# A change to a kernel

A Trainium2 kernel in raw Bass. Each change is traced through the code before it is run; then its result is given, and at the end why.

## The inputs

From the reference program:

~~~python
D_MODEL = 1024
BATCH = 1
SEQ = 512
DEPTH = 1
POOL_WIDTH = D_MODEL // 2
POOL_WINDOWS = (2, 4, 8, 16)
N_POOL_GROUPS = len(POOL_WINDOWS)
POOL_GROUP = POOL_WIDTH // N_POOL_GROUPS
N_HEADS = 8
HEAD_DIM = 64
ATTN_WIDTH = N_HEADS * HEAD_DIM
MOBA_BLOCK = 256
MOBA_TOPK = 3
Q_CHUNK = 32
D_FF = 4 * D_MODEL
N_BRANCHES = 2
IN_WIDTH = POOL_WIDTH + 3 * ATTN_WIDTH + N_BRANCHES * D_MODEL
EPS = 1e-6
NEG = -1e30
CHUNK = 64
D_CONV = D_MODEL
CONV_WIDTH = 31
SSM_EXPAND = 2
D_INNER = SSM_EXPAND * D_MODEL
N_SSM_HEADS = D_INNER // HEAD_DIM
D_STATE = 128
N_GROUPS = 4
SSM_CONV_WIDTH = 4
D_XBC = D_INNER + 2 * N_GROUPS * D_STATE
D_FF_2 = ((8 * D_MODEL // 3 + 255) // 256) * 256
IN_COLS = 2 * D_CONV + D_INNER + D_XBC + N_SSM_HEADS + 2 * D_MODEL
NORM_EPS = 1e-6
LN_EPS = 1e-5
_drawn_inputs = setup_inputs
def setup_inputs(seed=0):
    out = dict(first_inputs(seed))
    for name, value in second_inputs(seed + 1).items():
        if name != "x":
            out[name + "_2"] = value
    return out
def setup_inputs(seed=0):
    import zlib
    import numpy as np
    out = dict(_drawn_inputs(seed))
    spreads = {}
    factors = {'norm_mix_pre': 2.92,
     'b_gate': 8.0,
     'pool_scale': 3.743,
     'norm_mix_post': 3.606,
     'norm_mlp_pre': 4.129,
     'norm_mlp_post': 12.375,
     'b_ada_mix_2': 8.0,
     'norm_mix_w_2': 3.515,
     'conv_dw_b_2': 42.42,
     'conv_ln_w_2': 24.13,
     'conv_ln_b_2': 200.0,
     'ssm_conv_b_2': 59.146,
     'd_skip_2': 200.0,
     'ssm_norm_w_2': 18.254,
     'b_ada_ffn_2': 24.077,
     'norm_ffn_w_2': 8.0}
    for name, (base, spread) in spreads.items():
        noise = np.random.default_rng([zlib.crc32(name.encode()), seed]).standard_normal(out[name].shape)
        drawn = base * np.exp(spread * noise) if base else spread * noise
        out[name] = __import__('jax').numpy.asarray(drawn.astype(out[name].dtype))
    for name, factor in factors.items():
        out[name] = (out[name] * factor).astype(out[name].dtype)
    return out
~~~

## The kernel

This version passes the check below. Parts that the changes do not touch are left out, as marked.

~~~python
from contextlib import ExitStack
import numpy as np
import concourse.bass as bass
from concourse import mybir
F32 = mybir.dt.float32
F32R = mybir.dt.float32r
ACT = mybir.ActivationFunctionType
ALU = mybir.AluOpType
AX = mybir.AxisListType
P = 128
S = 512
D = 1024
KC = D // P
# ... lines 14 to 20 left out
GROUPS = 4
GH = 8
SSM_HEADS = GROUPS * GH
# ... lines 24 to 27 left out
ADA_PIECES = 8
ADA_LATE = 3
ADA_COLS = 12 * P
# ... lines 31 to 39 left out
P_GATE = P_GRP + 8 * GROUPS
# ... lines 41 to 52 left out
T_GATE = T_GRP + 16 * GROUPS
# ... lines 54 to 58 left out
T_END = T_FFN + FFN_GROUPS * (2 * FC + 8)
G_CONV_W, G_CONV_B = 0, 2 * CONV_TAPS
G_SSM_W = G_CONV_B + 2
G_SSM_B = G_SSM_W + 6 * SSM_TAPS
G_D = G_SSM_B + 6
GCOLS = G_D + 4
COLS = {}
def _cols():
    at = 0
# ... lines 68 to 79 stand in the diff
    B_USE_SSM = B_USE_CONV + KC
    B_USE_WOUT = B_USE_SSM + KC
    with ExitStack() as ctx:
        def sb(name, shape, dt=F32):
            return ctx.enter_context(nc.sbuf_tensor(name, shape, dt))
        def sem(name):
            return ctx.enter_context(nc.semaphore(name))
        gemm_bank = [ctx.enter_context(nc.psum_tensor(f"gemm_bank{b}", [P, S], F32)) for b in range(4)]
        aux = [ctx.enter_context(nc.psum_tensor(f"aux_bank{b}", [P, S], F32)) for b in range(4)]
# ... lines 89 to 95 left out
        CHUNK = S * 4
        b_at = nc.sbuf_base
        scratch = sb("scratch", [P, 16, S])
        b_hi = nc.alloc_sbuf_tensor_at("b_hi", [P, KC, S], F32R, offset=b_at)
        b_lo = nc.alloc_sbuf_tensor_at("b_lo", [P, KC, S], F32R, offset=b_at + KC * CHUNK)
        b_raw = scratch[:, KC:2 * KC, :]
        arena_at = nc.sbuf_base
        arena = sb("arena", [P, 32, S])
# ... lines 104 to 110 stand in the diff
        g_ssm = arena[:, 0:8, :]
        ssm_out = arena[:, 16:24, :]
        ffn_t = [arena[:, 22 + s, :] for s in range(2)]
        ffn_raw = [arena[:, 24 + s, :] for s in range(2)]
        x_dt = scratch[:, 2:6, :]
        state = scratch[:, 6:9, :]
        cb = scratch[:, 9, :]
        b_t = scratch[:, 10, :]
# ... lines 119 to 121 left out
        ln_sq = scratch[:, 0:8, :]
        u_buf = scratch[:, 12:14, :]
        gates = arena[:, 0:16, :]
        y = arena[:, 0:8, :]
        pool_x = arena[:, 16:20, :]
        probs = [arena[:, 20:24, :], scratch[:, 4:8, :]]
        probs_t = [arena[:, 24:28, :], scratch[:, 12:16, :]]
        y_attn = arena[:, 20:28, :]
        q_s = arena[:, 28, :]
        k_s = arena[:, 29, :]
        v_s = arena[:, 30, :]
        v_n = arena[:, 31, :]
        win = [arena[:, 28, :], arena[:, 29, :]]
# ... lines 135 to 137 left out
        first_sq = arena[:, 0:8, :]
        seg_pair = scratch[:, 14:16, :]
        ln_sum = b_n
# ... lines 141 to 143 left out
        dt_e, dt_s, dt_q = [scratch[:, 2, c * P:(c + 1) * P] for c in range(3)]
        dt_r, dt_p = [aux[3][:, c * P:(c + 1) * P] for c in range(1, 3)]
        da_t = scratch[:, 3, 0:P]
        cum = sb("cum", [SSM_HEADS, S])
        cum_t = sb("cum_t", [P, QT * SSM_HEADS])
        dt_t = sb("dt_t", [P, QT * SSM_HEADS])
        win_t = sb("win_t", [P, QT * SSM_HEADS])
        dec_t = sb("dec_t", [P, QT * SSM_HEADS])
# ... lines 152 to 158 stand in the diff
        h_sum = sb("h_sum", [P, QT])
        new_part = sb("new_part", [P, QT])
        new_sum = aux[3][:, 0:QT]
        rinv2 = sb("rinv2", [P, QT])
        one_gain2 = sb("one_gain2", [P, 2])
        group_inv = sb("group_inv", [P, GROUPS * QT])
        group_root = sb("group_root", [P, GROUPS * QT])
        sq = sb("sq", [P, 2, S])
# ... lines 167 to 180 left out
        cols = sb("cols", [P, NCOL])
# ... lines 182 to 184 left out
        ones = sb("ones", [P, P])
# ... lines 186 to 197 left out
        tile_done = sem("tile_done")
# ... lines 199 to 210 left out
        sum_done = sem("sum_done")
# ... lines 212 to 236 left out
        m_ready = sem("m_ready")
        ysq_ready = sem("ysq_ready")
        sq_sum_step = sem("sq_sum_step")
        relu_ready = sem("relu_ready")
        act_step = sem("act_step")
        y_step = sem("y_step")
        post_step = sem("post_step")
        h_ready = sem("h_ready")
# ... lines 245 to 253 stand in the diff
        da_ready = sem("da_ready")
        abs_ready = sem("abs_ready")
        exp_dt_ready = sem("exp_dt_ready")
        dt_step = sem("dt_step")
        cum_step = sem("cum_step")
        cum_stored = sem("cum_stored")
        row_loaded = [sem(f"row_loaded{s}") for s in range(3)]
        dtt_done = sem("dtt_done")
# ... lines 262 to 297 left out
        yz_ready = sem("yz_ready")
        u_sum_step = sem("u_sum_step")
        ln_sum_step = sem("ln_sum_step")
        ln_low_step = sem("ln_low_step")
# ... lines 302 to 304 left out
        ln_raw = sem("ln_raw")
# ... lines 306 to 320 left out
        def col(name, k):
            c = COLS[name] + k
            return cols[:, c:c + 1] if isinstance(c, int) else cols[:, bass.ds(c, 1)]
# ... lines 324 to 328 left out
        def chunk(t, k):
            if isinstance(k, int):
# ... lines 331 to 335 left out
        def add_squares(engine, q, chunks=range(1, KC - 1)):
            signal, base = added[q > 0], 6 * max(q - 1, 0)
            for k in chunks:
# ... lines 339 to 341 left out
                engine.tensor_tensor(sq_acc, sq_acc, sq[:, k % 2, :], ALU.add).then_inc(signal, 1)
        @block.sync
        def _(sp):
            sp.dma_start(cols[:, 0:KC], cols_in[:, 0:KC]).then_inc(gain_loaded, 16)
            for c in range(FIRST_PIECES):
                loaded = w_part_loaded[c] if c < FIRST_PIECES - 1 else w_loaded[0]
                sp.dma_start(raw[0][:, first_piece(c)], w_in[0][:, first_piece(c)]).then_inc(loaded, 16)
                sp.dma_start(h[:, 2 * c:2 * c + 2, :], x_in[:, 2 * c:2 * c + 2, :]).then_inc(x_loaded[c], 16)
            sp.dma_start(raw[1][:, :], w_in[1]).then_inc(w_loaded[1], 16)
            sp.dma_start(cols[:, KC:NCOL], cols_in[:, KC:NCOL]).then_inc(params_loaded, 16)
            sp.dma_start(poolw[:, :, :], poolw_in).then_inc(poolw_loaded, 16)
            with sp.Fori(1, P_END // 2) as i:
                for s in range(2):
                    sp.wait_ge(w_lo_ready, 2 * i + s - 1)
                    sp.dma_start(raw[s][:, :], w_in[bass.ds(2 * i + s, 1)].rearrange("a p n -> (a p) n")) \
                        .then_inc(w_loaded[s], 16)
            if P_END % 2:
                sp.wait_ge(w_lo_ready, P_END - 2)
                sp.dma_start(raw[0][:, :], w_in[P_END - 1]).then_inc(w_loaded[0], 16)
            for k in range(KC):
                sp.wait_ge(out_raw, k + 1)
                sp.dma_start(out[:, k, :], arena[:, k, :]).then_inc(out_done, 16)
            sp.wait_ge(out_done, 16 * KC)
        @block.gpsimd
        def _(pool):
            pool.memset(ones[:, :], 1.0).then_inc(const_step, 1)
            pool.wait_ge(const_step, 1)
            pool.affine_select(out=ident[:, :], in_=ones[:, :], compare_op=ALU.is_equal, fill=0.0, base=0,
# ... lines 370 to 377 left out
            pool.affine_select(out=causal[:, :], in_=ones[:, :], compare_op=ALU.is_ge, fill=0.0, base=0,
# ... lines 379 to 387 left out
            def panels_of(at, until):
                with pool.Fori(at, until) as i:
# ... lines 390 to 401 left out
            for k in range(KC):
                pool.wait_ge(post_step, KC + k + 1)
                pool.tensor_tensor(h[:, k, :], h[:, k, :], step3[k % 3], ALU.add).then_inc(h_ready, 1)
            panels_of(P_DT // 2 + 1, P_CONV // 2)
            low_parts(P_CONV // 2, 0)
            for k in range(1, 4):
                pool.wait_ge(sq_ready, SQ_LN + k + 1)
                if k >= 2:
                    pool.wait_ge(ln_low_step, k - 1)
                pool.tensor_tensor(ln_sq[:, 0, :], ln_sq[:, 0, :], ln_sq[:, k, :], ALU.add).then_inc(ln_low_step, 1)
# ... lines 412 to 416 left out
        def _(pe):
# ... lines 418 to 473 left out
            def sums(q):
                pe.wait_ge(added[q], KC - 1)
                for j in range(QT):
                    mm = pe.matmul(aux[0][:, j:j + 1], sq_acc[:, j * P:(j + 1) * P], ones[:, 0:1],
                                   start=(j == 0), stop=(j == QT - 1), skip_group_check=True)
                mm.then_inc(sum_done, 1)
            def spread(n):
                pe.wait_ge(rinv_ready, n + 1)
                for j in range(QT):
                    mm = pe.matmul(aux[1][:, j * P:(j + 1) * P], rinv[:, j:j + 1].to_broadcast([P, P]), ident[:, :],
# ... lines 484 to 514 left out
            def first_sums():
                pe.wait_ge(sq_ready, KC)
                pe.wait_ge(added[0], 6)
                for n, of in enumerate((first_sq[:, 5, :], sq_acc)):
                    for j in range(QT):
                        mm = pe.matmul(aux[0][:, j:j + 1], of[:, j * P:(j + 1) * P], ones[:, 0:1],
                                       start=(n == 0 and j == 0), stop=(n == 1 and j == QT - 1),
                                       skip_group_check=True)
                mm.then_inc(sum_done, 1)
# ... lines 524 to 619 left out
            def sums_of_sum(steps, squares_made=None):
# ... lines 621 to 625 left out
                for n, of in enumerate(parts):
                    for j in range(QT):
                        mm = pe.matmul(aux[0][:, j:j + 1], of[:, j * P:(j + 1) * P], ones[:, 0:1],
                                       start=(n == 0 and j == 0), stop=(n == len(parts) - 1 and j == QT - 1),
                                       skip_group_check=True)
                mm.then_inc(sum_done, 1)
# ... lines 632 to 636 left out
            def mlp(i, first):
# ... lines 638 to 640 left out
                    sums(1)
                tile_high(i, P_MLP + 1, T_MLP + 2, 8, 16, wide(2), a_hi, a_lo, first=True)
                if first:
                    spread(2)
                tile_low(i, P_MLP + 1, T_MLP + 2, 8, wide(2), a_hi, first=True)
                for j in range(3, 8):
                    tile(i, P_MLP + j // 2, T_MLP + j, 8, 16, wide(j), a_hi, a_lo, first=j % 2 == 0)
                tile_pair([(i, P_MLP + 4, T_MLP + 8 + j, 8, 16, wide(j)) for j in range(2)], b_hi, b_lo,
# ... lines 649 to 663 stand in the diff
                pe.wait_ge(cross_step, 2 * (KC - 2) + 1)
                for n, of in ((0, sq_sum), (1, gained_sum), (2, cross_sum)):
                    for j in range(QT):
                        mm = pe.matmul(aux[0][:, 3 * j + n:3 * j + n + 1], of[:, j * P:(j + 1) * P], ones[:, 0:1],
                                       start=(n == 0 and j == 0), stop=False, skip_group_check=True)
                mm.then_inc(early_sums, 1)
            def sums_of_last():
                pe.wait_ge(cross_step, 2 * (KC - 2) + 2)
                for j in range(QT):
                    pe.matmul(aux[0][:, 3 * j + 2:3 * j + 3], cross[:, j * P:(j + 1) * P], ones[:, 0:1],
# ... lines 674 to 678 left out
                mm.then_inc(sum_done, 2)
# ... lines 680 to 688 left out
            for j in range(QT):
                mm = pe.matmul(aux[2][:, j * P:(j + 1) * P], rinv2[:, j:j + 1].to_broadcast([P, P]), ident[:, :],
# ... lines 691 to 726 left out
            def turn_steps():
# ... lines 728 to 733 left out
                pe.matmul(aux[3][:, 0:SSM_HEADS], neg_exp_a[:, 0:1].to_broadcast([SSM_HEADS, P]), ident_h,
                          start=True, stop=True).then_inc(dtt_done, 1)
            def running_sums():
                pe.wait_ge(da_ready, 1)
                pe.matmul(aux[2][:, 0:P], causal[:, :], da_t, start=True, stop=True)
                pe.matmul(aux[2][:, P:2 * P], ones[:, :], da_t, start=True, stop=True)
# ... lines 740 to 834 left out
            with pe.Fori(1, GROUPS) as i:
                ssm_group(i, False)
            def gate_tile(j, thirds=(0, 1, 2)):
                blocks = [(2 * k + j % 2, k) for k in range(KC)]
                if 0 in thirds:
                    tile_high(0, P_GATE + j // 2, T_GATE + j, 0, 0, blocks, a_hi, a_lo, first=j % 2 == 0,
                              of=slice(0, KC // 2))
                if 1 in thirds:
                    high_products((T_GATE + j) % 4, (P_GATE + j // 2) % 2, blocks, a_hi, a_lo, of=slice(KC // 2, KC))
                if 2 in thirds:
                    tile_low(0, P_GATE + j // 2, T_GATE + j, 0, blocks, a_hi, first=j % 2 == 0)
            def token_sums(parts, signal):
                for n, of in enumerate(parts):
                    for j in range(QT):
                        mm = pe.matmul(aux[0][:, j:j + 1], of[:, j * P:(j + 1) * P], ones[:, 0:1],
                                       start=(n == 0 and j == 0), stop=(n == len(parts) - 1 and j == QT - 1),
                                       skip_group_check=True)
                mm.then_inc(signal, 1)
            gate_tile(0)
            pe.wait_ge(u_sum_step, KC)
# ... lines 855 to 867 stand in the diff
                              low_weights_first)
                    return
                for j in range(2):
                    tile(0, p, t + j, 0, 0, wide(j), hi, lo, first=j == 0)
            def group_sum(m):
                pe.wait_ge(group_step, 3 * m + 3)
                if m == 0:
                    pe.wait_ge(root_ready, 6)
                for j in range(QT):
                    mm = pe.matmul(aux[0][:, 4 * m + j:4 * m + j + 1], y_sq[0][:, j * P:(j + 1) * P], ones[:, 0:1],
# ... lines 878 to 884 left out
            for m in range(2):
# ... lines 886 to 891 left out
                if m == 0:
                    pe.wait_ge(ginv_ready, 1)
                    for q in (2, 3):
                        for j in range(QT):
                            mm = pe.matmul(aux[q][:, j * P:(j + 1) * P],
                                           group_inv[:, 4 * q + j:4 * q + j + 1].to_broadcast([P, P]), ident[:, :],
# ... lines 898 to 901 left out
            for q in (0, 1):
                for j in range(QT):
                    mm = pe.matmul(aux[q][:, j * P:(j + 1) * P],
                                   group_inv[:, 4 * q + j:4 * q + j + 1].to_broadcast([P, P]), ident[:, :],
# ... lines 906 to 939 left out
        def _(act):
# ... lines 941 to 962 left out
            def roots(n, sem_, value, e=0):
                act.wait_ge(sem_, value)
                act.activation(root[:, :], aux[0][:, 0:QT], ACT.Sqrt, bias=eps[:, e:e + 1], scale=1.0 / D) \
                    .then_inc(root_ready, 1)
            def load_ada(piece, slot):
                act.dma_start(ada_w[slot], ada_in[bass.ds(piece, 1)].rearrange("a p n -> (a p) n")) \
# ... lines 969 to 987 left out
            roots(0, sum_done, 1)
            with act.Fori(0, PAIRS) as i:
# ... lines 990 to 1003 left out
                round_weights(i, P_PAIR + 3, 4, 4, 8)
                exps(3)
                act.wait_ge(t_done, 9 * i + 1)
                act.activation(v_n, aux[2][:, :], ACT.Copy).then_inc(t_read, 1)
                for n in range(GH):
                    turned(n)
                    if n == 3:
                        round_weights(i, P_PAIR + 4, 4, 6, 8)
# ... lines 1012 to 1017 stand in the diff
                for k in (8 + m, m):
                    act.activation(gates[:, k, :], gates[:, k, :], ACT.Sigmoid, bias=col("b_gate", k)) \
                        .then_inc(gate_ready, 1)
                act.wait_ge(tile_done, T_BRANCH + m + 1)
                act.activation(y_attn[:, m, :], gemm_bank[m % 4][:, :], ACT.Copy).then_inc(bank_free[m % 4], 1)
                if m % 4 == 3:
                    round_weights(0, P_BRANCH + 2 + m // 4, 0, T_BRANCH + m + 1, 0)
            for g4 in range(4):
                act.wait_ge(einsum_done, g4 + 1)
                act.activation(b_hi[:, 4 + g4, :], aux[g4][:, :], ACT.Identity, scale=col("pool_scale", g4)) \
                    .then_inc(b_hi_ready, 1)
            for m in range(KC):
                act.wait_ge(m_ready, m + 1)
# ... lines 1031 to 1038 stand in the diff
                    act.wait_ge(tile_done, T_WOUT + 4 * i + j + 1)
                    act.wait_ge(sq_sum_step, 4 * i + max(j, 1))
                    act.activation(sq[:, j % 2, :], gemm_bank[(T_WOUT + j) % 4][:, :], ACT.Square).then_inc(ysq_ready, 1)
                    act.activation(chunk(y, 4 * i + j), gemm_bank[(T_WOUT + j) % 4][:, :], ACT.Copy) \
                        .then_inc(bank_free[(T_WOUT + j) % 4], 1)
                    if 4 * i + j in (1, 3, 5):
                        round_weights(i, P_WOUT + 2 + j // 2, 2, T_WOUT + j + 1, 4)
            roots(1, sum_done, 2)
            round_weights(0, P_MLP + 1, 0, T_MLP, 0)
            squares(1, "norm_mlp_pre")
            roots(2, sum_done, 3)
# ... lines 1050 to 1052 left out
            def next_ada(i, n):
                act.wait_ge(ada_used, ADA_PIECES * i + n)
                load_ada(ADA_PIECES * i + n + 1, (n + 1) % 2)
            def mlp(i, first, last):
# ... lines 1057 to 1069 left out
                if not last and not first:
                    next_ada(i, ADA_PIECES)
                for j in range(8):
                    t = T_MLP + 8 + j
                    if first and j <= ADA_LATE:
                        next_ada(0, ADA_PIECES - ADA_LATE + j)
# ... lines 1076 to 1090 left out
            act.wait_ge(sum_done, 4)
            act.activation(root[:, :], aux[0][:, 0:3 * QT].rearrange("p (j n) -> p j n", n=3)[:, :, 0], ACT.Sqrt,
                           bias=eps[:, 0:1], scale=1.0 / D).then_inc(root_ready, 1)
            act.wait_ge(new_step, 5)
            act.activation(root[:, :], new_sum, ACT.Sqrt, bias=eps[:, 0:1], scale=1.0 / D).then_inc(root_ready, 1)
# ... lines 1096 to 1100 left out
            act.wait_ge(mod_ready, MLP_GROUPS)
            operand_shifted(2, 0)
            act.activation(neg_exp_a[:, :], cols[0:SSM_HEADS, COLS["a_log"]:COLS["a_log"] + 1], ACT.Exp) \
# ... lines 1104 to 1107 left out
            act.activation(dt_x, gemm_bank[T_DT % 4][0:2 * SSM_HEADS, :], ACT.Identity,
                           bias=cols[0:2 * SSM_HEADS, COLS["dt_bias"]:COLS["dt_bias"] + 1]).then_inc(bank_free[T_DT % 4], 1)
# ... lines 1110 to 1121 left out
            def ssm_group(i, first):
# ... lines 1123 to 1129 left out
                def load_rows(k):
                    heads = cum_dram[bass.ds(GH * i + 2 * k, 2), :] if not first else cum_dram[2 * k:2 * k + 2, :]
                    act.dma_start(row_pair[k % 3][:, :, :], heads.unsqueeze(0).to_broadcast([P, 2, S])) \
# ... lines 1133 to 1155 left out
                def c4_end(n):
                    j = 4 + n
                    act.wait_ge(freed(j), free_value(T_GRP + j) + 4 * i)
                    if n < 4:
# ... lines 1160 to 1162 left out
                        act.activation(e_row[n % 2], sq[:, n % 2, :], ACT.Silu).then_inc(silu_ready, 1)
                        act.wait_ge(silu_ready, 6 * i + n + 1)
                        act.activation(chunk(y_ssm, 4 * i + n), e_row[n % 2], ACT.Copy).then_inc(xcopy, 1)
                    else:
                        act.activation([b_t, c_t][n - 4], sq[:, n % 2, :], ACT.Silu).then_inc(silu_ready, 1)
# ... lines 1168 to 1226 left out
                for q in range(4):
                    act.wait_ge(freed(12 + q), free_value(T_GRP + 12 + q) + 4 * i)
                    act.activation(zbuf[q], zbuf[q], ACT.Silu).then_inc(z_ready, 1)
            exp_steps()
            ssm_group(0, True)
            with act.Fori(1, GROUPS) as i:
# ... lines 1233 to 1236 left out
            act.wait_ge(yz_ready, 4 * GROUPS)
            for k in range(KC):
                act.wait_ge(centered, k + 1)
                act.activation(ln_sq[:, k, :], conv_u[:, k, :], ACT.Square).then_inc(sq_ready, 1)
            after(P_GATE, T_GATE)
            roots(5, sum_done, 6, e=1)
            load_table(ACT.Silu)
            for q in range(2):
                act.wait_ge(tap[q], (CONV_TAPS - 1) * GROUPS)
            def store_gate(j):
                t = T_GATE + j
                act.wait_ge(tile_done, t + 1)
                act.activation(g_ssm[:, j, :], gemm_bank[t % 4][:, :], ACT.Copy).then_inc(bank_free[t % 4], 1)
            def silu_value(k):
                value = b_raw[:, k, :]
                act.wait_ge(b_hi_ready, B_USE_CONV + k + 1)
                act.activation(value, value, ACT.Silu, bias=col("conv_ln_b", k)).then_inc(ln_silu, 1)
# ... lines 1254 to 1271 stand in the diff
            def group_squares(m):
                for k in range(4 * m, 4 * m + 4):
                    if m and k == 4 * m:
                        act.wait_ge(sq_read, m)
                    act.activation(y_sq[k % 4], y_ssm[:, k, :], ACT.Square).then_inc(sq_ready, 1)
            group_squares(0)
            for j in range(4):
                t = T_GATE + j
# ... lines 1280 to 1288 left out
            act.wait_ge(sq_read, GROUPS)
            act.activation(group_root[:, :], aux[0][:, 0:GROUPS * QT], ACT.Sqrt, bias=eps[:, 0:1],
# ... lines 1291 to 1322 left out
            roots(6, sum_done, 7)
            after(P_WOUT2 + 3, T_WOUT2 + 6)
            operand_shifted(3, 24)
            def ffn_up(grp, i, j, p_it, t_it, n_it):
# ... lines 1327 to 1331 left out
                act.activation(ffn_t[(FC * grp + j) % 2], gemm_bank[t % 4][:, :], ACT.Silu).then_inc(bank_free[t % 4], 1)
# ... lines 1333 to 1351 left out
            roots(7, sum_done, 8)
        @block.vector
        def _(dve):
# ... lines 1355 to 1359 left out
            def normed_shifted(n, q, base, part):
# ... lines 1361 to 1366 left out
                for k in range(KC):
                    dve.wait_ge(a_hi_ready, base + k + 1)
                    dve.scalar_tensor_tensor(a_lo[:, k, :], a_raw[:, k, :],
                                             mod[:, 24 * part + k:24 * part + k + 1], a_hi[:, k, :].bitcast(F32),
                                             ALU.add, ALU.subtract).then_inc(a_lo_ready, 1)
# ... lines 1372 to 1383 left out
            def residual(n, gain, base, a_used):
# ... lines 1385 to 1393 left out
                for k in range(KC):
# ... lines 1395 to 1397 left out
                    dve.tensor_tensor(h[:, k, :], h[:, k, :], aux[2 + k % 2][:, :], ALU.add).then_inc(h_ready, 1)
# ... lines 1399 to 1421 left out
            dve.tensor_tensor(sq_acc, first_sq[:, 6, :], first_sq[:, 7, :], ALU.add).then_inc(added[0], 1)
            for k in range(5):
                dve.wait_ge(sq_ready, k + 1)
                dve.wait_ge(added[0], k + 1)
                dve.tensor_tensor(sq_acc, sq_acc, first_sq[:, k, :], ALU.add).then_inc(added[0], 1)
# ... lines 1427 to 1437 left out
            with dve.Fori(0, PAIRS) as i:
# ... lines 1439 to 1446 left out
                for qt in range(QT + 1):
                    if qt < QT:
                        n = P * (qt + 1)
                        for head in range(2):
                            u = 2 * qt + head
                            dve.wait_ge(s_done, 8 * i + u + 1)
                            dve.scalar_tensor_tensor(probs[head][:, qt, 0:n], dist[:, S - n:S],
                                                     slopes[:, bass.ds(2 * i + head, 1)],
                                                     aux[head][:, 0:n], ALU.mult, ALU.add).then_inc(s_read, 1)
# ... lines 1456 to 1482 left out
            for g in range(4):
# ... lines 1484 to 1486 left out
                for lvl in range(g + 1):
# ... lines 1488 to 1490 left out
                    dve.tensor_tensor(dst[:, d:S], src[:, d:S], src[:, 0:S - d], ALU.add).then_inc(win_step, 1)
# ... lines 1492 to 1518 left out
            for m in range(KC):
# ... lines 1520 to 1523 left out
                dve.tensor_tensor(a_raw[:, m, :], gates[:, 8 + m, :], bank, ALU.add).then_inc(m_ready, 1)
# ... lines 1525 to 1530 left out
            dve.memset(sq_sum, 0.0).then_inc(sq_sum_step, 1)
            with dve.Fori(0, 2) as i:
                for j in range(4):
                    dve.wait_ge(ysq_ready, 4 * i + j + 1)
                    dve.wait_ge(sq_sum_step, 4 * i + j + 1)
                    dve.tensor_tensor(sq_sum, sq_sum, sq[:, j % 2, :], ALU.add).then_inc(sq_sum_step, 1)
            for b in range(4):
                dve.wait_ge(bank_free[b], 1 + (T_WOUT + 8) // 4)
            residual(1, "norm_mix_post", 0, 16)
# ... lines 1540 to 1556 stand in the diff
                    t = T_MLP + j
                    dve.wait_ge(tile_done, t + 16 * i + 1)
                    bank = gemm_bank[t % 4][:, :]
                    dve.scalar_tensor_tensor(bank, bank, 0.0, r_row, ALU.max, ALU.mult).then_inc(relu_ready, 1)
                    n = j - ADA_LATE if first else j
                    if n >= 0:
                        ada_product(i, n)
                    dve.wait_ge(act_step, 8 * i + j + 1)
                    dve.tensor_tensor(b_lo[:, j, :], bank, b_hi[:, j, :].bitcast(F32), ALU.subtract) \
# ... lines 1566 to 1568 left out
                for j in range(8):
# ... lines 1570 to 1574 left out
                    else:
                        dve.tensor_tensor(y[:, j, :], y[:, j, :], bank, ALU.add).then_inc(y_step, 1)
                    dve.wait_ge(y_step, 8 * i + j + 1)
                    dve.sem_inc(bank_free[t % 4], 1)
                    if first and j < ADA_LATE:
                        ada_product(0, ADA_PIECES - ADA_LATE + j)
# ... lines 1581 to 1587 left out
                    if last and j < 7:
                        if j:
                            dve.wait_ge(cross_step, 2 * j)
                            dve.tensor_tensor(cross_sum, cross_sum, cross, ALU.add).then_inc(cross_step, 1)
                        dve.wait_ge(ysq_ready, 8 + j + 1)
                        dve.wait_ge(sq_sum_step, 10 + j)
                        dve.tensor_tensor(sq_sum, sq_sum, sq[:, j % 2, :], ALU.add).then_inc(sq_sum_step, 1)
                        if j:
# ... lines 1596 to 1598 left out
                            dve.tensor_tensor(gained_sum, gained_sum, gained_sq[j % 2], ALU.add).then_inc(gained_step, 1)
                    if last and j == KC - 2:
                        dve.wait_ge(mod_ready, MLP_GROUPS)
                        for part, name in enumerate(("norm_mix_w", "norm_ffn_w")):
                            dve.scalar_tensor_tensor(gain2[:, KC * part:KC * part + KC],
                                                     mod[:, 24 * part + KC:24 * part + 2 * KC], 1.0,
                                                     cols[:, COLS[name]:COLS[name] + KC], ALU.add, ALU.mult) \
                                .then_inc(gain2_ready, 1)
            dve.wait_ge(c_ready, 1)
# ... lines 1608 to 1629 left out
            dve.scalar_tensor_tensor(new_sum, summed(2), 2.0, new_part[:, :], ALU.mult, ALU.add).then_inc(new_step, 1)
# ... lines 1631 to 1633 left out
            dve.tensor_tensor(new_sum, new_sum, h_sum[:, :], ALU.add).then_inc(new_step, 1)
# ... lines 1635 to 1648 left out
            for k in range(KC):
                dve.wait_ge(a_hi_ready, 3 * KC + k + 1)
                dve.scalar_tensor_tensor(a_lo[:, k, :], a_raw[:, k, :], mod[:, k:k + 1], a_hi[:, k, :].bitcast(F32),
                                         ALU.add, ALU.subtract).then_inc(a_lo_ready, 1)
            def softplus_steps():
# ... lines 1654 to 1660 left out
                step(dve.tensor_scalar(dt_s, dt_e, 2.0, None, ALU.add))
# ... lines 1662 to 1665 left out
                for odd in range(15, 1, -2):
                    step(dve.scalar_tensor_tensor(dt_p, dt_p, 1.0 / odd, dt_q, ALU.add, ALU.mult))
                step(dve.scalar_tensor_tensor(dt_p, dt_p, 1.0, dt_s, ALU.add, ALU.mult))
                step(dve.tensor_scalar(dt_s, aux[2][:, 0:P], 0.0, None, ALU.max))
                step(dve.scalar_tensor_tensor(dt_t[:, :], dt_p, 2.0, dt_s, ALU.mult, ALU.add))
                by_head = lambda ap: ap.rearrange("p (c h) -> p c h", c=QT)
                dve.scalar_tensor_tensor(by_head(da_t), by_head(dt_t[:, :]), -1.0,
                                         aux[3][:, 0:SSM_HEADS].unsqueeze(1).to_broadcast([P, QT, SSM_HEADS]),
# ... lines 1674 to 1680 left out
            def ssm_group(i, first):
# ... lines 1682 to 1687 left out
                def taps(count, chunks=(0, 1)):
                    for _ in range(count):
                        q = min(chunks, key=lambda c: next_tap[c])
                        d = next_tap[q]
                        next_tap[q] += 1
                        if d == 1:
                            dve.wait_ge(conv_init, 2 * i + q + 1)
                        else:
                            dve.wait_ge(tap[q], (CONV_TAPS - 1) * i + d - 1)
                        dve.scalar_tensor_tensor(aux[q][:, d:S], u_buf[:, q, 0:S - d],
                                                 gc(G_CONV_W + CONV_TAPS * q + CONV_TAPS - 1 - d), aux[q][:, d:S],
                                                 ALU.mult, ALU.add).then_inc(tap[q], 1)
                dve.tensor_copy(gcol[:, :], cols[:, bass.ds(COLS["group"] + GCOLS * i, GCOLS)]).then_inc(gcol_ready, 1)
# ... lines 1701 to 1709 left out
                for q in range(2):
# ... lines 1711 to 1716 left out
                    if first and q == 0:
                        taps(3, (0,))
                        keep_sums()
                        taps(4, (0,))
                    elif first:
                        taps(6, (1,))
                    else:
                        taps((11, 6)[q], (q,))
                def conv4(n):
# ... lines 1726 to 1729 left out
                    for d in range(1, SSM_TAPS):
                        ins = dve.scalar_tensor_tensor(acc[:, d:S], bank[:, 0:S - d],
                                                       gc(G_SSM_W + SSM_TAPS * n + SSM_TAPS - 1 - d), acc[:, d:S],
                                                       ALU.mult, ALU.add)
# ... lines 1734 to 1738 left out
                def x_times_dt(k):
                    dve.wait_ge(xst_done, 4 * i + k + 1)
                    heads = lambda ap: ap.rearrange("p c (h f) -> p c h f", h=2)
                    dve.tensor_tensor(heads(x_dt[:, :, k * P:(k + 1) * P]),
                                      heads(aux[2 + k % 2][:, :].rearrange("p (c f) -> p c f", c=QT)),
                                      dt_g[:, :, 2 * k:2 * k + 2].unsqueeze(3).to_broadcast([P, QT, 2, HEAD]),
                                      ALU.mult).then_inc(xdt_ready, 1)
                def per_head(ap, vals):
                    return ap.rearrange("p (h f) -> p h f", h=GH), vals.unsqueeze(2).to_broadcast([P, GH, HEAD])
# ... lines 1748 to 1753 left out
                def next_state(c):
# ... lines 1755 to 1764 left out
                    dve.tensor_tensor(state[:, c, :], state[:, c, :], bank, ALU.add).then_inc(st_ready, 1)
# ... lines 1766 to 1770 left out
                def skip(k):
# ... lines 1772 to 1774 left out
                    dve.scalar_tensor_tensor(yk, yk, gc(G_D + k), aux[2 + k % 2][:, :], ALU.mult, ALU.add) \
                        .then_inc(yskip, 1)
                for n in range(6):
# ... lines 1778 to 1781 left out
                    taps(4 if first and n < 4 else 3)
# ... lines 1783 to 1786 left out
                taps(5)
                dve.wait_ge(cb_done, i + 1)
                dve.tensor_tensor(cb.rearrange("p (c l) -> p c l", c=QT), aux[3][:, :].rearrange("p (c l) -> p c l", c=QT),
                                  causal[:, :].unsqueeze(1).to_broadcast([P, QT, P]), ALU.mult).then_inc(cbm_ready, 1)
                dve.wait_ge(cbm_ready, i + 1)
                for n in range(3):
                    next_state(n)
                    if n < 2:
                        taps(2)
                for k in range(GH // 2):
# ... lines 1797 to 1803 stand in the diff
                for q in range(2):
                    if first and q == 0:
                        dve.tensor_copy(u_sum, aux[q][:, :]).then_inc(u_sum_step, 1)
                    else:
                        dve.wait_ge(u_sum_step, 2 * i + q)
                        dve.tensor_tensor(u_sum, u_sum, aux[q][:, :], ALU.add).then_inc(u_sum_step, 1)
                skip(3)
                for q in range(4):
# ... lines 1812 to 1818 left out
            with dve.Fori(1, GROUPS) as i:
                ssm_group(i, False)
            dve.wait_ge(mean_spread, 1)
            for k in range(KC + 2):
                if k < KC:
                    dve.scalar_tensor_tensor(conv_u[:, k, :], aux[1][:, :], -1.0 / D, conv_u[:, k, :],
                                             ALU.mult, ALU.add).then_inc(centered, 1)
                if k >= 7:
                    dve.wait_ge(sq_ready, SQ_LN + k - 1)
                    if k == 7:
                        dve.tensor_tensor(ln_sum, ln_sq[:, 4, :], ln_sq[:, 5, :], ALU.add).then_inc(ln_sum_step, 1)
# ... lines 1830 to 1835 stand in the diff
            dve.wait_ge(yz_ready, 4 * GROUPS)
            for k in range(KC):
                dve.scalar_tensor_tensor(b_raw[:, k, :], conv_u[:, k, :], col("conv_ln_w", k), aux[1][:, :],
                                         ALU.mult, ALU.mult).then_inc(ln_raw, 1)
            for k in range(KC):
                dve.wait_ge(ln_silu, k + 1)
                dve.tensor_tensor(b_lo[:, k, :], b_raw[:, k, :], b_hi[:, k, :].bitcast(F32),
                                  ALU.subtract).then_inc(b_lo_ready, 1)
            for k in range(KC):
                t = T_CONV + k
                if k % 2 == 0:
                    for n in range(1, 4):
# ... lines 1848 to 1850 left out
                        dve.tensor_tensor(y_sq[0], y_sq[0], y_sq[n], ALU.add).then_inc(group_step, 1)
# ... lines 1852 to 1873 left out
            for k in range(KC + 1):
                if k < KC:
# ... lines 1876 to 1879 left out
                    dve.tensor_tensor(ssm_out[:, k, :], ssm_out[:, k, :], gemm_bank[t % 4][:, :], ALU.add) \
# ... lines 1881 to 1884 left out
                    dve.tensor_tensor(b_raw[:, k, :], ssm_out[:, k, :], g_conv[:, k, :], ALU.add).then_inc(merged, 1)
# ... lines 1886 to 1889 left out
            def add_gated(k, t, part, n, done_count):
# ... lines 1891 to 1894 left out
                g_ = mod[:, c:c + 1] if isinstance(c, int) else mod[:, bass.ds(c, 1)]
                dve.scalar_tensor_tensor(hk, gemm_bank[t % 4][:, :], g_, hk, ALU.mult, ALU.add).then_inc(h_ready, 1)
                dve.wait_ge(h_ready, n + 1)
                dve.sem_inc(bank_free[t % 4], 1)
            def add_square(k, first, n):
                dve.wait_ge(ysq_ready, n + k + 1)
                dve.wait_ge(sq_sum_step, first + k)
                dve.tensor_tensor(sq_sum, sq_sum, sq[:, k % 2, :], ALU.add).then_inc(sq_sum_step, 1)
# ... lines 1903 to 1941 left out
            for k in range(KC):
                dve.scalar_tensor_tensor(arena[:, k, :], h[:, k, :], col("final_norm_w", k), aux[1][:, :],
                                         ALU.mult, ALU.mult).then_inc(out_raw, 1)
def panels(w, kc, mc):
    n = w.shape[1] // (mc * P)
    return w.reshape(kc, P, n, mc * P).transpose(2, 1, 0, 3).reshape(n, P, kc * mc * P)
INPUTS = """x norm_mix_pre w_in b_gate pool_w pool_scale w_branch_pool w_branch_attn w_out norm_mix_post
norm_mlp_pre w_up w_down norm_mlp_post c_2 w_ada_mix_2 b_ada_mix_2 norm_mix_w_2 w_in_2 conv_dw_w_2 conv_dw_b_2
conv_ln_w_2 conv_ln_b_2 w_conv_out_2 ssm_conv_w_2 ssm_conv_b_2 dt_bias_2 a_log_2 d_skip_2 ssm_norm_w_2 w_ssm_out_2
w_out_2 w_ada_ffn_2 b_ada_ffn_2 norm_ffn_w_2 w_ffn_in_2 w_ffn_down_2 final_norm_w_2""".split()
def weight_stream(v):
    def pick(w, chunks):
        return np.concatenate([w[:, c * P:(c + 1) * P] for c in chunks], axis=1)
    w_in, up, down = v["w_in"], v["w_up"], v["w_down"]
    stream = [panels(pick(w_in, [4 + i, 8 + i, 12 + i, i] + [16 + 4 * i + j for j in range(4)]), KC, 2)
              for i in range(PAIRS)]
    stream += [panels(v["w_branch_attn"], 4, 4), panels(v["w_branch_pool"], 4, 4), panels(v["w_out"], KC, 2)]
    for g in range(MLP_GROUPS):
        stream += [panels(up[:, g * D:(g + 1) * D], KC, 2), panels(down[g * D:(g + 1) * D, :], KC, 2)]
# ... lines 1961 to 1963 left out
    dt = np.zeros((D, 2 * P), np.float32)
# ... lines 1965 to 1967 left out
    for g in range(GROUPS):
# ... lines 1969 to 1972 left out
    stream += [panels(pick(gates, range(8, 12)), KC, 2), panels(v["w_conv_out_2"], KC, 2),
               panels(pick(gates, range(12, 16)), KC, 2),
               panels(v["w_ssm_out_2"][D:], KC, 2), panels(v["w_ssm_out_2"][:D], KC, 2), panels(v["w_out_2"], KC, 2)]
    ffn, ffn_down = v["w_ffn_in_2"], v["w_ffn_down_2"]
    for g in range(FFN_GROUPS):
        chunks = range(FC * g, FC * g + FC)
        stream.append(panels(pick(ffn, [c + half for c in chunks for half in (0, FFN_GROUPS * FC)]), KC, 2))
        rows = np.zeros((16 * P, D), np.float32)
        rows[:FC * P] = ffn_down[FC * P * g:FC * P * (g + 1)]
        stream.append(panels(rows, 16, 1))
    return np.ascontiguousarray(np.concatenate(stream, axis=0))
def columns(v):
    def cols(a):
        return a.reshape(-1, P).T
    def heads(a):
        out = np.zeros((P, 1), np.float32)
        out[:SSM_HEADS, 0] = a
# ... lines 1990 to 1996 stand in the diff
    wide_b, short_b = cols(v["conv_dw_b_2"]), cols(v["ssm_conv_b_2"])
    d = cols(np.repeat(v["d_skip_2"], HEAD))
    for g in range(GROUPS):
        own = [4 * g + j for j in range(4)] + [16 + g, 20 + g]
        parts += [wide[:, 2 * g:2 * g + 2].reshape(P, -1), wide_b[:, 2 * g:2 * g + 2], short[:, own].reshape(P, -1),
                  short_b[:, own], d[:, 4 * g:4 * g + 4]]
    return np.ascontiguousarray(np.concatenate(parts, axis=1))
def kernel(**inputs):
    import concourse.bacc as bacc
# ... lines 2006 to 2018 stand in the diff
    aps = [nc.dram_tensor(n + "_dram", a.shape, F32, kind="ExternalInput").ap() for n, a in arrays.items()]
    out = nc.dram_tensor("out_t_dram", (P, KC, S), F32, kind="ExternalOutput").ap()
    build(nc, *aps, out)
    r = run_bass_kernel_spmd(nc, [{n + "_dram": a for n, a in arrays.items()}], core_ids=[0])
    return r.results[0]["out_t_dram"].transpose(1, 0, 2).reshape(D, S).T[None]
~~~

## The check

Each version is built for the chip and then run in the instruction-level simulator with its race detector on. The run must end, and the outputs must be finite and agree with the reference within bounds. A version can fail by a data race, a semaphore race, a deadlock, NaN or inf, wrong values, a read of memory that it has not written, or a refusal by the build. The simulator fills memory that was never written with NaN and refuses most reads of bytes that still belong to an earlier tile.

## Change 1, to the kernel above

~~~diff
--- before.py
+++ after.py
@@ -68,12 +68,12 @@
     for name, n in [("norm_mix_pre", 8), ("b_gate", 16), ("pool_scale", 4), ("norm_mix_post", 8),
                     ("norm_mlp_pre", 8), ("norm_mlp_post", 8), ("b_ada", 48), ("norm_mix_w", 8),
                     ("norm_ffn_w", 8), ("final_norm_w", 8), ("conv_ln_w", 8), ("conv_ln_b", 8), ("ssm_norm_w", 16),
-                    ("c", 8), ("dt_bias", 1), ("a_log", 1), ("group", GCOLS * GROUPS)]:
+                    ("dt_bias", 1), ("a_log", 1), ("group", GCOLS * GROUPS)]:
         COLS[name] = at
         at += n
     return at
 NCOL = _cols()
-def build(nc, x_in, w_in, cols_in, poolw_in, ada_in, out):
+def build(nc, x_in, w_in, cols_in, poolw_in, ada_in, c_in, out):
     A_USE_SSM = 4 * KC
     A_USE_FFN = A_USE_SSM + KC
     B_USE_CONV = KC + MLP_GROUPS * KC
@@ -104,7 +104,7 @@
         f_hi = nc.alloc_sbuf_tensor_at("f_hi", [P, FC, S], F32R, offset=arena_at)
         f_lo = nc.alloc_sbuf_tensor_at("f_lo", [P, FC, S], F32R, offset=arena_at + FC * CHUNK)
         ada_w = [arena[:, 20 + 3 * s:23 + 3 * s, :].rearrange("p a n -> p (a n)") for s in range(2)]
-        ada_acc = arena[:, 26:29, :].rearrange("p a n -> p (a n)")
+        c_row = arena[:, 30:32, :].rearrange("p a n -> p (a n)")
         conv_u = arena[:, 0:8, :]
         y_ssm = arena[:, 8:24, :]
         g_conv = arena[:, 24:32, :]
@@ -152,7 +152,8 @@
         cum_g, dt_g, win_g, dec_g = [sb(n, [P, QT, GH]) for n in ("cum_g", "dt_g", "win_g", "dec_g")]
         gcol = sb("gcol", [P, GCOLS])
         causal = sb("causal", [P, P])
-        c_silu = sb("c_silu", [P, KC])
+        mod_part = sb("mod_part", [P, 12])
+        mod_half = sb("mod_half", [P, 1])
         mod = sb("mod", [P, 48])
         gain2 = sb("gain2", [P, 2 * KC])
         neg_exp_a = sb("neg_exp_a", [SSM_HEADS, 1])
@@ -245,9 +246,9 @@
         out_done = sem("out_done")
         ada_loaded0 = sem("ada_loaded0")
         ada_loaded1 = sem("ada_loaded1")
+        c_loaded = sem("c_loaded")
         c_ready = sem("c_ready")
         ada_used = sem("ada_used")
-        mod_done = sem("mod_done")
         mod_ready = sem("mod_ready")
         gain2_ready = sem("gain2_ready")
         decay_ready = sem("decay_ready")
@@ -649,15 +650,6 @@
                           (b_hi_ready, KC + KC * i + 1), (b_lo_ready, 1 + KC + KC * i + 1), False)
                 for j in range(2, 8):
                     tile(i, P_MLP + 4 + j // 2, T_MLP + 8 + j, 8, 16, wide(j), b_hi, b_lo, first=j % 2 == 0)
-                    j0 = 4 if first else 2
-                    if j0 <= j < j0 + 4:
-                        if j == j0:
-                            pe.wait_ge(ada_used, ADA_PIECES * i + ADA_PIECES)
-                        for m in range(3 * (j - j0), 3 * (j - j0) + 3):
-                            mm = pe.matmul(aux[2][:, m:m + 1], ada_acc[:, m * P:(m + 1) * P], ones[:, 0:1],
-                                           start=True, stop=True)
-                        if j == j0 + 3:
-                            mm.then_inc(mod_done, 1)
             def sums_of_parts():
                 pe.wait_ge(sq_sum_step, 17)
                 pe.wait_ge(gained_step, KC - 2)
@@ -855,13 +847,12 @@
             pe.wait_ge(uc_ready, KC)
             pe.matmul(aux[1][:, :], ones[:, :], u_sum, start=True, stop=True).then_inc(mean_spread, 1)
             gate_tile(1)
-            gate_tile(2)
-            pe.wait_ge(ln_sum_step, 3)
-            pe.wait_ge(ln_low_step, 3)
-            token_sums((ln_sq[:, 0, :], ln_sum), sum_done)
-            gate_tile(3, (0,))
+            gate_tile(2, (0, 1))
+            pe.wait_ge(ln_sum_step, 4)
+            token_sums((ln_sum,), sum_done)
+            gate_tile(2, (2,))
             spread(5)
-            gate_tile(3, (1, 2))
+            gate_tile(3)
             def full(p, t, hi, lo, hi_ready=None, lo_ready=None, low_weights_first=False):
                 if hi_ready is not None:
                     tile_pair([(0, p, t + j, 0, 0, wide(j)) for j in range(2)], hi, lo, hi_ready, lo_ready,
@@ -1012,6 +1003,7 @@
                 round_weights(i, P_PAIR + 5, 4, 8, 8)
                 act.wait_ge(pv_done, 2 * i + 2)
                 act.activation(chunk(b_hi, i), aux[3][:, :], ACT.Copy).then_inc(b_hi_ready, 1)
+            act.dma_start(c_row, c_in.to_broadcast([P, D])).then_inc(c_loaded, 16)
             for b in range(4):
                 act.wait_ge(bank_free[b], 1 + 2 * PAIRS)
             for m in range(KC):
@@ -1031,8 +1023,9 @@
                 act.activation(a_hi[:, m, :], a_raw[:, m, :], ACT.Copy).then_inc(a_hi_ready, 1)
                 if m % 4 == 3:
                     round_weights(0, P_WOUT + m // 4, 0, T_BRANCH + 8 + m + 1, 0)
+            act.wait_ge(c_loaded, 16)
+            act.activation(c_row, c_row, ACT.Silu).then_inc(c_ready, 1)
             act.wait_ge(params_loaded, 16)
-            act.activation(c_silu[:, :], cols[:, COLS["c"]:COLS["c"] + KC], ACT.Silu).then_inc(c_ready, 1)
             load_table(ACT.Sqrt)
             for i in range(2):
                 for j in range(4):
@@ -1254,18 +1247,13 @@
             def silu_operand(k):
                 act.wait_ge(ln_raw, k + 1)
                 act.activation(b_hi[:, k, :], b_raw[:, k, :], ACT.Silu, bias=col("conv_ln_b", k)).then_inc(b_hi_ready, 1)
-            silu_operand(0), silu_operand(1), silu_operand(2)
-            store_gate(0)
-            silu_operand(3)
-            store_gate(1)
-            silu_operand(4)
-            silu_value(0)
-            silu_operand(5)
-            silu_value(1)
+            store_gate(0), store_gate(1)
+            for k in range(KC):
+                silu_operand(k)
+            store_gate(2)
+            for k in range(5):
+                silu_value(k)
             after(P_GATE + 1, T_GATE + 2)
-            silu_operand(6), silu_operand(7)
-            silu_value(2), silu_value(3), silu_value(4)
-            store_gate(2)
             silu_value(5)
             store_gate(3)
             silu_value(6), silu_value(7)
@@ -1540,17 +1528,26 @@
             low_parts(2 * KC, "norm_mlp_pre")
             root_row(2)
             def ada_product(i, n):
+                w, m = ada_w[n % 2], 3 * (n // 2)
+                def whole_tile(at, m):
+                    return dve.tensor_tensor_reduce(w[:, at:at + D], w[:, at:at + D], c_row, 1.0, 0.0, ALU.mult, ALU.add,
+                                                    mod_part[:, m:m + 1])
                 dve.wait_ge(ada_loaded[n % 2], 16 * (4 * i + n // 2 + 1))
-                if n == 0:
-                    dve.tensor_scalar(ada_acc, ada_w[0], c_silu[:, 0:1], None, ALU.mult).then_inc(ada_used, 1)
+                if n == 0 and not (isinstance(i, int) and i == 0):
+                    dve.wait_ge(mod_ready, i)
+                if n % 2 == 0:
+                    whole_tile(0, m)
+                    dve.tensor_tensor_reduce(w[:, D:], w[:, D:], c_row[:, 0:S], 1.0, 0.0, ALU.mult, ALU.add,
+                                             mod_half[:, :]).then_inc(ada_used, 1)
                 else:
                     dve.wait_ge(ada_used, ADA_PIECES * i + n)
-                    dve.scalar_tensor_tensor(ada_acc, ada_w[n % 2], c_silu[:, n:n + 1], ada_acc,
-                                             ALU.mult, ALU.add).then_inc(ada_used, 1)
+                    dve.tensor_tensor_reduce(w[:, 0:S], w[:, 0:S], c_row[:, S:D], 1.0, mod_half[:, :], ALU.mult, ALU.add,
+                                             mod_part[:, m + 1:m + 2])
+                    whole_tile(S, m + 2).then_inc(ada_used, 1)
             def add_mod(i):
-                dve.wait_ge(mod_done, i + 1)
+                dve.wait_ge(ada_used, ADA_PIECES * i + ADA_PIECES)
                 dve.tensor_tensor(mod[:, bass.ds(12 * i, 12)] if not isinstance(i, int) else mod[:, 12 * i:12 * i + 12],
-                                  aux[2][:, 0:12],
+                                  mod_part[:, :],
                                   cols[:, bass.ds(COLS["b_ada"] + 12 * i, 12)], ALU.add).then_inc(mod_ready, 1)
             def mlp(i, first, last):
                 for j in range(8):
@@ -1797,7 +1794,7 @@
                     weigh(2 * k), weigh(2 * k + 1)
                     if k:
                         skip(k - 1)
-                    taps(4)
+                    taps((3, 4, 4, 5)[k])
                 assert next_tap == [CONV_TAPS, CONV_TAPS]
                 for q in range(2):
                     dve.wait_ge(tap[q], (CONV_TAPS - 1) * (i + 1))
@@ -1830,6 +1827,9 @@
                     else:
                         dve.wait_ge(ln_sum_step, k - 7)
                         dve.tensor_tensor(ln_sum, ln_sum, ln_sq[:, k - 2, :], ALU.add).then_inc(ln_sum_step, 1)
+            dve.wait_ge(ln_low_step, 3)
+            dve.wait_ge(ln_sum_step, 3)
+            dve.tensor_tensor(ln_sum, ln_sum, ln_sq[:, 0, :], ALU.add).then_inc(ln_sum_step, 1)
             inverse(5)
             dve.wait_ge(r_ready, 6)
             dve.wait_ge(centered, KC)
@@ -1990,7 +1990,7 @@
         return out
     parts = [cols(v[n]) for n in ("norm_mix_pre", "b_gate", "pool_scale", "norm_mix_post", "norm_mlp_pre",
                                   "norm_mlp_post", "b_ada_mix_2", "b_ada_ffn_2", "norm_mix_w_2", "norm_ffn_w_2",
-                                  "final_norm_w_2", "conv_ln_w_2", "conv_ln_b_2", "ssm_norm_w_2", "c_2")]
+                                  "final_norm_w_2", "conv_ln_w_2", "conv_ln_b_2", "ssm_norm_w_2")]
     parts += [heads(v["dt_bias_2"]), heads(v["a_log_2"])]
     wide = v["conv_dw_w_2"].reshape(CONV_TAPS, KC, P).transpose(2, 1, 0)
     short = v["ssm_conv_w_2"].reshape(SSM_TAPS, 24, P).transpose(2, 1, 0)
@@ -2006,13 +2006,15 @@
     from concourse.bass_utils import run_bass_kernel_spmd
     v = {n: np.asarray(inputs[n]) for n in INPUTS}
     v = {n: a if n == "final_norm_w_2" else a[0] for n, a in v.items()}
-    ada = [v[n].reshape(KC, P, 2, ADA_COLS).transpose(2, 0, 1, 3) for n in ("w_ada_mix_2", "w_ada_ffn_2")]
+    ada = [v[n].T.reshape(2, 12, P, D).transpose(0, 2, 1, 3).reshape(2, P, ADA_PIECES, ADA_COLS).transpose(0, 2, 1, 3)
+           for n in ("w_ada_mix_2", "w_ada_ffn_2")]
     arrays = {
         "x_t": np.ascontiguousarray(v["x"].T.reshape(KC, P, S).transpose(1, 0, 2)),
         "weights": weight_stream(v),
         "cols": columns(v),
         "pool_w": np.ascontiguousarray(v["pool_w"].transpose(1, 0, 2)),
         "ada": np.ascontiguousarray(np.concatenate(ada).reshape(4 * ADA_PIECES, P, ADA_COLS)),
+        "c_row": np.ascontiguousarray(v["c_2"].reshape(1, D)),
     }
     assert arrays["weights"].shape == (P_END, P, PANEL) and arrays["cols"].shape == (P, NCOL)
     nc = bacc.Bacc("TRN2", target_bir_lowering=False, num_devices=1, dynamic_dma_scratch_size=2048)
~~~

### Trace

**1. Diff, hunk by hunk.**
- `_cols`/`build`: column `c` goes; `c_in` is a new argument.
- `ada_acc` (arena 26:29) goes; `c_row` is arena 30:32, viewed as [P, 1024].
- `c_silu` goes; `mod_part` [P,12] and `mod_half` [P,1] arrive.
- Semaphore `c_loaded` replaces `mod_done`.
- PE `mlp`: the modulation matmuls into aux[2] and the `ada_used` wait go.
- PE gates: tile 2 is split round `token_sums((ln_sum,), sum_done)`, which waits for `ln_sum_step` 4; tile 3 becomes whole.
- ScalarE: broadcast DMA into `c_row`, then in-place Silu, `c_ready`.
- ScalarE gates: `store_gate(0), store_gate(1)` move ahead of all `silu_operand` calls; `store_gate(2)` moves too.
- VectorE: `ada_product` uses `tensor_tensor_reduce`; `add_mod` waits on `ada_used` and reads `mod_part`.
- VectorE `ssm_group`: `taps((3, 4, 4, 5)[k])`.
- VectorE LN: a fourth `ln_sum` addition.
- Host: `c_2` leaves the columns, `ada` is transposed, `c_row` is added.

**2. Columns.** The list in `_cols` and the host `parts` both lose 8 columns at the same place, before `dt_bias`. Later names shift together. Closed.

**3. Who owns arena 30:32 when the DMA lands?** `v_s` is arena 30 and `v_n` arena 31. ScalarE issues the DMA after `act.wait_ge(pv_done, 2 * i + 2)` of the last pair, and the products that read `v_n` are then complete; `v_s` was consumed by the turns behind `t_done`. `win` is arena 28 and 29, `y_attn` ends at 27, `ada_w` ends at 25. Later `g_conv` covers 24:32, after the modulation. Some buffer definitions (lines 135 to 137, 141 to 143) are left out, so nothing further can be shown. The source [1, 1024] broadcast to [P, 1024] matches the destination, and a DMA source may repeat, as the Trainium skill's DMA page says.

**4. Is `c_row` ready for its readers?** `act.wait_ge(c_loaded, 16)` is the full count of one DMA; the Silu increments `c_ready`, and `dve.wait_ge(c_ready, 1)` stands after the definition of `mlp` on VectorE. The load is complete before the Silu, and the Silu before the products.

**5. Piece arithmetic.** Host: [1024, 3072] transposed is [3072, 1024], reshaped (2, 12, 128, 1024), then (2, 128, 8, 1536), giving pieces of [128, 1536]. Piece 0 holds tile 0 and the first 512 columns of tile 1; piece 1 the other 512 and tile 2.
- n=0: m=0, columns 0:1024 into `mod_part[0]`, 1024:1536 times `c_row[:, 0:512]` into `mod_half`.
- n=1: m=0, 0:512 times `c_row[:, 512:1024]` seeded by `mod_half` into `mod_part[1]`, 512:1536 into `mod_part[2]`.
- n=4: m=6. n=7: m=9, writing 10 and 11.
All 12 are filled, with equal shapes. The operands are SBUF on VectorE, all reached from partition 0.

**6. Does the odd piece read a stale `mod_half`?** The DVE page warns that program order alone does not protect a [P,1] statistic used as the next scalar. Here `mod_half`'s writer carries `.then_inc(ada_used, 1)` and n=1 waits for `ada_used` 8i+1. The write at n=2 follows the read at n=1 behind VectorE's own wait for `b_lo_ready`, which covers a `b_lo` subtraction issued after that read; the preserved value was consumed by an older instruction. Reuse of `mod_part` by the next group is held by `dve.wait_ge(mod_ready, i)`. `add_mod` waits for 8i+8. Its call sites fall in lines left out, but the old `mod_done` wait already required all eight products of the group first.

**7. Slot reuse.** `next_ada` with n=1 loads piece 2 into slot 0 after `ada_used` 1; both in-place reductions of piece 0 precede that increment in FIFO order. The last piece of a group gives 8i+8. This agrees.

**8. Taps.** 3+4+4+5 = 16, as 4×4 was. Before `for q in range(2)` the asserted total is unchanged. Closed.

**9. LN sum.** VectorE: k=7 gives `ln_sum_step` 1 (chunks 4 and 5), k=8 gives 2 (chunk 6), k=9 gives 3 (chunk 7). GpSimd makes 0+1+2+3 with `ln_low_step` 3. The new addition waits for 3 and 3 and increments to 4. PE waits for 4, then sums one operand. `token_sums` with one part starts at n=0, j=0 and stops at j=3. Aux[0] is apart from gemm bank (T_GATE+2)%4, whose group stays open meanwhile, so the zero region of `first_mm` does not touch it.

**10. Can PE and ScalarE block each other?** `roots(5, sum_done, 6)` needs `token_sums`, which now follows only the high thirds of tile 2, previously the whole tile. `spread(5)` follows the low third and needs `rinv_ready` 6. VectorE reaches that from `roots(5)`. No cycle appears in the printed lines.

**11. What do the moved gate stores overwrite?** `store_gate(j)` writes `g_ssm[:, j, :]`. The definitions are `g_ssm = arena[:, 0:8, :]` and `conv_u = arena[:, 0:8, :]`. Chunk 0 of the gate is therefore the same bytes as `conv_u[:, 0, :]`. Its last reader is VectorE:
`dve.scalar_tensor_tensor(b_raw[:, k, :], conv_u[:, k, :], col("conv_ln_w", k), aux[1][:, :], ...).then_inc(ln_raw, 1)`.

**12. Is the store held until that read?** The new ScalarE order is `roots(5, sum_done, 6, e=1)`, `load_table(ACT.Silu)`, the `tap` waits (120 each), then `store_gate(0)`. It waits only for `tile_done` T_GATE+1, which PE reached before `token_sums`. Nothing there waits for `ln_raw`. In the old order `silu_operand(0), silu_operand(1), silu_operand(2)` came first, and their `act.wait_ge(ln_raw, k + 1)` reached 3 before `store_gate(0)`; `silu_operand(3)` preceded `store_gate(1)`. That guard is gone for chunks 0 and 1.

**13. How the schedule falls.** VectorE's read of `conv_u[:, 0, :]` must follow `inverse(5)`, which takes the root ScalarE has just made, then `spread(5)` on PE behind the low third of tile 2, then the wait for `yz_ready`. ScalarE after that root has a table load and satisfied waits only. The copies into arena 0 and 1 will probably land before VectorE reads, and in any case no semaphore orders the write with the read. LN would take gate values in chunks 0 and 1 as well.

**14. Remaining stores.** `store_gate(2)` follows `silu_operand(7)`, so `ln_raw` is 8: ordered. `store_gate(3)` is later still. `silu_value(k)` waits for `b_hi_ready` and alters `b_raw` after `silu_operand(k)` read it: ordered.

**15. Weighing.** The modulation rewrite and the LN sum hold on the printed lines. The unguarded ScalarE write of arena chunks 0 and 1 against VectorE's `conv_u` reads is present on every schedule. Wrong values would follow from it, but the race detector should meet the unordered pair first. The forecast is a data race at `store_gate(0)`.

Verdict before the run: it fails with a data race (chance of passing: 4 in 100).

### Result

The version failed with a data race.

~~~text
RaceCondition: Single-core race (core 0)
READ(arena) without proper synchronization with prior op WRITE(arena) which is Activation instruction #738, but this READ is only synchronized with Activation instructions through #736.
Prior Instruction I-6796 : ACT Activation wait:S[tile_done]>=186 out=[dt.float32@arena_set:[[16384, 128], [1, 512]]] in=[dt.float32@gemm_bank1_set:[[512, 128], [1, 512]], 0, 1, 0] func=ActivationFunctionType.Copy  update:S[bank_free1]++1
Current Instruction I-9158 : DVE TensorScalarPtr wait:S[yz_ready]>=16 out=[dt.float32@scratch_set+4096:[[8192, 128], [1, 512]]] in=[dt.float32@arena_set:[[16384, 128], [1, 512]], dt.float32@cols_set+124:[[550, 128], [1, 1]], dt.float32@aux_bank1_set:[[512, 128], [1, 512]]] op0=AluOpType.mult reverse0=False op1=AluOpType.mult reverse1=False apply_transpose=False is_tensor_scalar_addr=False is_scalar_tensor_tensor=True is_tensor_tensor_scan=False negate_second_output=False  update:S[ln_raw]++1
~~~

## Trying a fix

Steps 11 and 12 found this fault. The WRITE is `store_gate(0)`: `tile_done` >= 186, `gemm_bank1` copied to chunk 0 of `arena`. The READ of `conv_u` increments `ln_raw`. A repair must put `ln_raw` 2 ahead of both hoisted stores; stores 2 and 3 already follow `ln_raw` 8.

~~~diff
--- before.py
+++ after.py
@@ -1248,4 +1248,5 @@
                 act.wait_ge(ln_raw, k + 1)
                 act.activation(b_hi[:, k, :], b_raw[:, k, :], ACT.Silu, bias=col("conv_ln_b", k)).then_inc(b_hi_ready, 1)
+            act.wait_ge(ln_raw, 2)
             store_gate(0), store_gate(1)
             for k in range(KC):
~~~

VectorE raises `ln_raw` to 2 only after reading chunks 0 and 1 of `conv_u`, so both copies then follow their reads. The main new risk is a deadlock: those reads need `spread(5)`, and the gate tiles on PE before it use other banks than the two held by tiles 0 and 1, so no cycle shows. A later fault, hidden behind the first, or wrong modulation values remain possible, since left-out lines such as `after` cannot be checked. Chance of passing: 86 in 100.

The patched version passed the check.

The run confirms that the repaired order passes the check in the simulator; it was not run on a chip. The wait cures the fault, and the stores stay ahead of all `silu_operand` calls. They give up running before VectorE's two reads. The forecast's "must put `ln_raw` 2 ahead of both hoisted stores" is stricter than the rule: `store_gate(0)` needs only `ln_raw` 1, and `store_gate(1)` needs 2. The forecast's "the gate tiles on PE before it use other banks" holds only for `gate_tile(2)`, bank 3; tiles 0 and 1 also precede `spread(5)`.

## Why change 1 failed

Where two tensors name the same bytes, a write of those bytes through the one must be ordered after the last read through the other that still needs their old values. The Trainium skill's architecture page gives the rule: engines run independently, and only semaphores order them.

Before the change the order came from calls whose purpose was different. Three `silu_operand` calls stood ahead of `store_gate(0)` and a fourth ahead of `store_gate(1)`, and their `act.wait_ge(ln_raw, k + 1)` also covered the reads of `conv_u`. A chip could normalise gate values in place of convolution values.

The trace in hindsight. The forecast was right, and by the real cause. Step 12 decided it, resting on the alias in step 11: between the root and `store_gate(0)` "Nothing there waits for `ln_raw`". Recounting confirms the tap waits of 120, the old guards of `ln_raw` 3 and 4, and `ln_raw` 8 before `store_gate(2)`. Step 13's expectation that the copies land before the reads is borne out for chunk 0 by the message, which lists the write as prior. Step 3 rested partly on left-out buffer definitions and step 6 on left-out call sites. The patched version keeps the modulation, tap and LN-sum changes and passes, which settles those doubts for the simulator only; no run tested these hunks alone.

To carry over. When stores are moved earlier on an engine and their destination aliases a buffer another engine still reads, check which wait in the calls they overtake had held them back, and that a wait, direct or through other engines, still orders each store after the read of the same bytes.
